# Two-layer block with attention, mLSTM, convolution and pooling branches, and FFN

A Trainium2 kernel in Tile, and a series of changes to it. Each change is traced through the code, then its result is given.

The kernel runs two layers over 512 main and 256 context tokens, holding the normalised, modulated input as a high and a low part in `UH` and `UL`, so that each large product is a few reduced-precision `PE` passes accumulated in PSUM. Most weights stream through a ring of five `raw` slots (layer 1 adds two, and four more before its FFN) and three `wh` slots; `split` writes the low part over the raw weights. Most other scratch comes from a software arena whose `Pool` objects hand out fixed byte ranges while the code is traced. Python generators, interleaved by `run` at given rates, set the code order of attention, gates, mLSTM heads, branches, FFN and the `mod_dve` modulation work. The framework adds the waits between engines for accesses to the same bytes, following that code order.

## The inputs

The reference program's inputs, by name, type and shape:

~~~text
x: float32 [1, 512, 1024]
c: float32 [1, 1024]
ctx: float32 [1, 256, 1024]
c_ctx: float32 [1024]
w_mod: float32 [2, 1024, 6144]
b_mod: float32 [2, 6144]
norm_g: float32 [2, 4, 1024]
w_in: float32 [2, 1024, 8976]
mlstm_qk_conv: float32 [2, 3, 1024]
mlstm_gate_bias: float32 [2, 4, 4]
pool_w: float32 [2, 4, 128, 128]
pool_scale: float32 [2, 512]
attn_sink: float32 [2, 8]
sconv_w: float32 [2, 3, 512]
w_branch: float32 [2, 4, 512, 1024]
w_out: float32 [2, 1024, 1024]
ffn_up: float32 [2, 1024, 5632]
ffn_conv: float32 [2, 3, 5632]
ffn_down: float32 [2, 2816, 1024]
~~~

## The kernel

This version passes the check below. Parts that the changes do not touch are left out, as marked.

~~~python
import math
from itertools import cycle
from contextlib import ExitStack
import concourse.bass as bass
import concourse.tile as tile
from concourse import mybir
from concourse.bass import ds, ts
from concourse._compat import with_exitstack
F32 = mybir.dt.float32
F32R = mybir.dt.float32r
AF = mybir.ActivationFunctionType
ALU = mybir.AluOpType
AX = mybir.AxisListType
PSUM = bass.MemoryType.PSUM
P = 128
ARENA = 121 * 256
RATE_GATES = (1, 1.2)
RATE_MOD = 0.25
FIRST_GATES = (9, 18)
GATE_STOPS = (8, 16)
KV_CUT = (512, 256)
EDGES = ((0, 3, 6, 9, 12, 15, 17, 22), (0, 4, 8, 12, 15, 18, 22))
DOWN_ROWS = (5, 4)
DOWN_AHEAD = (2, 1)
D = 1024
KC = 8
TX = 512
TC = 256
T = 768
NT = 6
HM = 4
DFF = 2816
NF = DFF // P
EPS = 1e-6
O_Q, O_K, O_V, O_O, O_G, O_P = 0, 512, 1024, 1536, 2048, 2064
O_AQ, O_AK, O_AV = 2576, 3088, 3216
# ... lines 37 to 66 left out
):
    nc = tc.nc
    PE, ACT, DVE, POOL = nc.tensor, nc.scalar, nc.vector, nc.gpsimd
    uid = [0]
    def nm(s):
        uid[0] += 1
        return f"{s}_{uid[0]}"
    def pool(name, side):
        return tc.alloc_tile_pool(name=nm(name), bufs=1, side=side)
    def t(p, shape, tag, dt=F32, bufs=1):
        return p.tile(shape, dt, tag=tag, name=nm(tag), bufs=bufs)
    class Arena:
        def __init__(self, base, words):
            self.base = base
            self.free = [[0, words, 0]]
            self.clock = 0
        def take(self, n, top=False):
# ... lines 84 to 118 left out
            return off, n
        def give(self, off, n):
            self.clock += 1
            self.free.append([off, n, self.clock])
            self.free.sort()
    class Pool:
        def __init__(self, top=False):
            self.tags = {}
            self.top = top
        def tile(self, shape, dt, tag, name=None, bufs=1):
            n = math.prod(shape[1:])
            slots = self.tags.setdefault(tag, [])
            if len(slots) < bufs:
                s = arena.take(n, self.top)
            else:
                s = slots.pop(0)
                assert s[1] >= n, tag
            slots.append(s)
            return at(name, shape, dt, arena.base + 4 * s[0])
        def place(self, tag):
            return arena.base + 4 * self.tags[tag][-1][0]
        def release(self, *tags):
            for tg in tags or list(self.tags):
                for s in self.tags.pop(tg):
                    arena.give(*s)
    RAW, WH = 5, 3
    words = 2 * KC * T + (RAW + WH) * 1024 + ARENA
    nc.alloc_sbuf_tensor("slab", [P, words], F32)
    base = nc.sbuf_base - 4 * words
    perm = pool("perm", "left")
    def at(name, shape, dt, off):
        return nc.alloc_sbuf_tensor_at(nm(name), shape, dt, offset=off).ap()
    UH = at("UH", [P, KC, T], F32R, base)
    UL = at("UL", [P, KC, T], F32R, base + 4 * KC * T)
    ring = base + 8 * KC * T
    arena = Arena(ring + 4096 * (RAW + WH), ARENA)
    slots = {
        "raw": [ring + 4096 * i for i in range(RAW)],
        "wh": [ring + 4096 * (RAW + i) for i in range(WH)],
    }
    def slot(kind):
        s = slots[kind].pop(0)
        slots[kind].append(s)
        return s
    def more_slots(raw):
        for _ in range(raw):
            slots["raw"].append(arena.base + 4 * arena.take(1024)[0])
    ps_ = {"mm": 2, "b2": 1, "b1": 2, "pool": tc.alloc_tile_pool(name="psum", bufs=1, space=PSUM)}
    def pst(tag, w):
        return ps_["pool"].tile([P, w], F32, tag=tag, name=nm(tag), bufs=ps_[tag])
    def mm():
        return pst("mm", 1024)
    def b2():
        return pst("b2", 1024)
    def b1():
        return pst("b1", 512)
    def small(tag, n, bufs):
        return perm.tile([P, n], F32, tag=tag, name=nm(tag), bufs=bufs)
# ... lines 177 to 209 left out
    low = [POOL]
    def split(raw):
        raw, off = raw
        h = at("wh", [P, 1024], F32R, slot("wh"))
        lo = at("wl", [P, 1024], F32R, off)
        ACT.copy(h, raw)
        low[0].tensor_sub(lo, raw, h.bitcast(F32))
        return h, lo
    def load(src, k):
        off = slot("raw")
        raw = at("raw", [P, 1024], F32, off)
        nc.sync.dma_start(raw.rearrange("p (k c) -> p k c", k=k), src)
        return raw, off
    ahead = {}
    def wcols(l, w, col):
        if (l, col) in ahead and w.tensor.name == w_in.tensor.name:
            return ahead.pop((l, col))
        return split(load(w[:, col : col + P].rearrange("(k p) c -> p k c", p=P), KC))
    def umap(part, q):
        a, b = {0: (0, TX), 1: (TX, T), None: (0, T)}[part]
        return [(UL if q else UH)[:, k, a:b] for k in range(KC)]
    def spans(hx, hc, cut=TX):
        return ([(0, c0, c0 + cut) for c0 in range(0, TX, cut)] if hx else []) + ([(1, TX, T)] if hc else [])
    def even(hc):
        return [(None, 0, T // 2), (None, T // 2, T)] if hc else [(0, 0, TX)]
    def wide(ps, hc):
        return ps[:, TX - T // 2 : TX + T // 2] if hc else ps
    def proj_steps(ps, wh, wl, uh, ul, n, off, sps, stops=(), parts=1):
        passes = []
        for c in range(parts):
# ... lines 240 to 250 left out
    def proj(*args):
        for _ in proj_steps(*args):
            pass
    def fm_steps(wts, ps, sps, stops=(), parts=1):
        u = [{sp[0]: umap(sp[0], q) for sp in sps} for q in range(2)]
        return proj_steps(ps, *wts, u[0], u[1], KC, lambda i: i * P, sps, stops, parts)
    def fm(l, w, col, hc, place=mm):
        wts = wcols(l, w, col)
        ps = wide(place(), hc)
        for _ in fm_steps(wts, ps, even(hc)):
            pass
        return ps
# ... lines 263 to 279 left out
    def params(l, q):
        prow = perm.tile([P, P], F32, tag="prow", name=nm("prow"), bufs=1)
# ... lines 282 to 288 left out
        pc = perm.tile([P, 120], F32, tag="pcol", name=nm("pcol"), bufs=2)
        DVE.tensor_copy(pc, ps[:, 0:120])
        sk = perm.tile([P, 8], F32, tag="sink", name=nm("sink"), bufs=2)
        q.dma_start(sk, attn_sink[l].partition_broadcast(P))
        return pc, sk
    def conv_params(l):
        fc = perm.tile([P, 132], F32, tag="fcol", name=nm("fcol"), bufs=2)
        fr = ffn_conv[l].rearrange("n (k q) -> (n k) q", q=P)
        for i in range(2):
            fro = perm.tile([66, P], F32, tag="prow", name=nm("frow"), bufs=1)
            nc.sync.dma_start(fro, fr[66 * i : 66 * (i + 1), :])
            ps = b1()
            PE.transpose(ps[:, 0:66], fro, ident[0:66, 0:66])
            DVE.tensor_copy(fc[:, 66 * i : 66 * (i + 1)], ps[:, 0:66])
        return fc
    pcs = {}
    halves = (slice(0, D // 2), slice(D // 2, D))
    mods = [perm.tile([P, 6, KC, 2], F32, tag="mod", name=nm("mod"), bufs=2) for _ in range(2)]
    def mod_finish(l, ch, row, md, ks=slice(0, KC)):
        pc = pcs[l][0]
        ps = b1()
        for k in range(KC)[ks]:
            PE.transpose(
                ps[:, 2 * k : 2 * k + 2],
                row[k // 4][0:2, (k % 4) * P : (k % 4 + 1) * P],
                ident[0:2, 0:2],
            )
        mc = mods[l][:, ch, ks]
        shape = [P, len(range(KC)[ks]), 2]
        DVE.tensor_tensor(
            mc,
            ps[:, 0:16].rearrange("p (k v) -> p k v", v=2)[:, ks],
            pc[:, ch * 8 : ch * 8 + 8][:, ks].unsqueeze(2).to_broadcast(shape),
            op=ALU.add,
        )
        if ch in (1, 4):
            g = pc[:, 48 + (0 if ch == 1 else 16) :][:, 0:8][:, ks]
            DVE.scalar_tensor_tensor(mc, mc, 1.0, g.unsqueeze(2).to_broadcast(shape), op0=ALU.add, op1=ALU.mult)
        elif ch in (2, 5):
            g = pc[:, 48 + (8 if ch == 2 else 24) :][:, 0:8]
            gc = md.tile([P, 2, KC], F32, tag="gc", name=nm("gc"), bufs=1)
            DVE.tensor_tensor(
                gc.rearrange("p v k -> p k v"), mc, g.unsqueeze(2).to_broadcast([P, KC, 2]), op=ALU.mult
            )
            ps2 = b1()
            PE.transpose(ps2[0:16, 0:P], gc.rearrange("p v k -> p (v k)"), ident)
            gr = md.tile([16, P], F32, tag="gr", name=nm("gr"), bufs=1)
            DVE.tensor_copy(gr, ps2[0:16, 0:P])
            nc.sync.dma_start(gdram[l, ch // 3].rearrange("v (k q) -> (v k) q", q=P), gr)
    def mod_dve(l, ch, md):
        vs = (0, 1) if (l == 0 or ch < 2) else (0,)
        row = []
        for hf in range(2):
            acc = {v: md.tile([P, 512], F32, tag=f"macc{v}", name=nm("macc"), bufs=1) for v in vs}
            for k2 in range(4):
                mr = md.tile([P, 2, 512], F32, tag="mraw", name=nm("mraw"), bufs=2)
                nc.sync.dma_start(
                    mr,
                    w_mod[l, k2 * 256 : (k2 + 1) * 256, ch * D + hf * 512 : ch * D + (hf + 1) * 512].rearrange(
                        "(k p) c -> p k c", p=P
                    ),
                )
                for kk in range(2):
                    k = 2 * k2 + kk
                    for v in vs:
                        if k == 0:
                            DVE.tensor_scalar(acc[v], mr[:, kk], sc[:, k, v : v + 1], None, op0=ALU.mult)
                        else:
                            DVE.scalar_tensor_tensor(
                                acc[v], mr[:, kk], sc[:, k, v : v + 1], acc[v], op0=ALU.mult, op1=ALU.add
                            )
                if k2 == 1:
                    yield
            ps = b1()
            hi = at("mh", [P, 2, 512], F32R, md.place("mraw"))
            for i, v in enumerate(vs):
                lo = at("ml", [P, 512], F32R, md.place(f"macc{v}"))
                ACT.copy(hi[:, v], acc[v])
                low[0].tensor_sub(lo, acc[v], hi[:, v].bitcast(F32))
                for m in (hi[:, v], lo):
                    PE.matmul(
                        ps[0:2, :],
                        lhsT=selr[:, v, :],
                        rhs=m,
                        start=i == 0 and m is not lo,
                        stop=i == len(vs) - 1 and m is lo,
                    )
            r = md.tile([2, 512], F32, tag="mrow", name=nm("mrow"), bufs=2)
            ACT.copy(r, ps[0:2, :])
            row.append(r)
            yield
        mod_finish(l, ch, row, md)
    def mod_load(tag, ch, hf, k2, md):
        mr = md.tile([P, 2, 512], F32, tag=tag, name=nm(tag), bufs=4)
        nc.sync.dma_start(
            mr,
            w_mod[0, k2 * 256 : (k2 + 1) * 256, ch * D + hf * 512 : ch * D + (hf + 1) * 512].rearrange(
                "(k p) c -> p k c", p=P
            ),
        )
        return mr
    def mod_row(ch, hf, ps, md):
        r = md.tile([2, 512], F32, tag=f"row{ch}", name=nm("mrow"), bufs=2)
        ACT.copy(r, ps[0:2, :])
        mod_finish(0, ch, {hf: r}, md, slice(4 * hf, 4 * hf + 4))
    def mod_first(ch, hf, md):
        acc = [md.tile([P, 512], F32, tag=f"macc{v}", name=nm("macc"), bufs=1) for v in range(2)]
        for k2 in range(4):
            mr = mod_load("mraw", ch, hf, k2, md)
            for kk in range(2):
                k = 2 * k2 + kk
                for v in range(2):
                    if k == 0:
# ... lines 402 to 408 left out
        for v in range(2):
            PE.matmul(ps[0:2, :], lhsT=sel[:, v, :], rhs=acc[v], start=v == 0, stop=v == 1)
        mod_row(ch, hf, ps, md)
        yield
    def mod_pe(ch, hf, md):
        ps = b1()
        for k2 in range(4):
            mr = mod_load("praw", ch, hf, k2, md)
            for kk in range(2):
                k = 2 * k2 + kk
                PE.matmul(ps[0:2, :], lhsT=sc[:, k, :], rhs=mr[:, kk], start=k == 0, stop=k == KC - 1)
            yield
        mod_row(ch, hf, ps, md)
    def square(np_, ss, src):
        sq = np_.tile([P, D // 2], F32, tag="sq", name=nm("sq"), bufs=2)
        ACT.activation(sq, src, AF.Square, scale=D**-0.5, accum_out=ss)
    def rstd(s0, s1):
        ms = small("ms", 1, 6)
        POOL.tensor_scalar(ms, s0, s1, EPS, op0=ALU.add, op1=ALU.add)
        r = small("rs", 1, 6)
        POOL.tensor_tensor(r, ms, mhalf, op=ALU.pow)
        return r
    def to_u(np_, l, which, j0, xns, ks=range(KC)):
        part = 0 if j0 < 4 else 1
        n = len(xns) * P
        o = j0 * P
        a, b = mods[l][:, 3 * which + 1], mods[l][:, 3 * which]
        for k in ks:
            ps = b1()
            for i, xn in enumerate(xns):
                PE.transpose(ps[:, i * P : (i + 1) * P], xn[:, k * P : (k + 1) * P], ident)
            tt = np_.tile([P, n], F32, tag="tt", name=nm("tt"), bufs=3)
            ACT.activation(
                tt, ps[:, 0:n], AF.Identity, scale=a[:, k, part : part + 1], bias=b[:, k, part : part + 1]
            )
            DVE.tensor_copy(UH[:, k, o : o + n], tt)
            DVE.tensor_sub(UL[:, k, o : o + n], tt, UH[:, k, o : o + n].bitcast(F32))
            yield
    def gains(np_, l, which, hc):
        gs = []
        for part in range(2 if hc else 1):
            g = np_.tile([P, D], F32, tag=f"gt{part}", name=nm("gt"), bufs=1)
            nc.sync.dma_start(g, gdram[l, which, part].partition_broadcast(P))
            gs.append(g)
        return gs
    def residual(np_, gs, j, y, src, v, dst, last):
        xr = np_.tile([P, D], F32, tag="xr", name=nm("xr"), bufs=2)
        nc.sync.dma_start(xr, src)
        s0 = small("ss", 2, 8)
        for i, h in enumerate(halves):
            square(np_, s0[:, i : i + 1], y[:, h])
            DVE.tensor_mul(v[:, h], y[:, h], gs[0 if j < 4 else 1][:, h])
        r = rstd(s0[:, 0:1], s0[:, 1:2])
        s1 = None if last else small("ss", 2, 8)
        for i, h in enumerate(halves):
            DVE.scalar_tensor_tensor(xr[:, h], v[:, h], r, xr[:, h], op0=ALU.mult, op1=ALU.add)
            if not last:
                square(np_, s1[:, i : i + 1], xr[:, h])
        nc.sync.dma_start(dst, xr)
        if not last:
            r = rstd(s1[:, 0:1], s1[:, 1:2])
            ACT.activation(v[:, halves[0]], xr[:, halves[0]], AF.Copy, scale=r)
            DVE.tensor_scalar(v[:, halves[1]], xr[:, halves[1]], r, None, op0=ALU.mult)
    def dwconv(dst, src, w, hc):
        n = T if hc else TX
        ACT.activation(dst[:, 0:n], src[:, 0:n], AF.Copy, scale=w[1])
        for a, b in ((0, TX),) + (((TX, T),) if hc else ()):
            DVE.scalar_tensor_tensor(
                dst[:, a + 1 : b], src[:, a : b - 1], w[0], dst[:, a + 1 : b], op0=ALU.mult, op1=ALU.add
            )
            DVE.scalar_tensor_tensor(
                dst[:, a : b - 1], src[:, a + 1 : b], w[2], dst[:, a : b - 1], op0=ALU.mult, op1=ALU.add
            )
    def gate_prep(l, gp, cols):
        graw = t(gp, [P, KC, 16], "graw")
        nc.sync.dma_start(graw, w_in[l][:, O_G : O_G + 16].rearrange("(k p) c -> p k c", p=P))
        gh = t(gp, [P, KC, 100], "gh", F32R)
        gl = t(gp, [P, KC, 100], "gl", F32R)
        POOL.memset(gh.bitcast(F32), 0.0)
        POOL.memset(gl.bitcast(F32), 0.0)
        brow = t(gp, [1, 100], "brow")
        POOL.memset(brow, 0.0)
        ones = t(gp, [1, 256], "ones")
        POOL.memset(ones, 1.0)
        for i, q in enumerate((0, 2, 1, 3)):
            s = graw[:, :, 4 * q : 4 * q + 4]
            ACT.copy(gh[:, :, 32 * i : 32 * i + 4], s)
            DVE.tensor_sub(gl[:, :, 32 * i : 32 * i + 4], s, gh[:, :, 32 * i : 32 * i + 4].bitcast(F32))
            nc.sync.dma_start(brow[:, 32 * i : 32 * i + 4], gate_bias[l, q : q + 1, :])
        ps = mm()
        for c0 in range(0, T, 256):
            PE.matmul(ps[0:100, c0 : c0 + 256], lhsT=brow, rhs=ones, start=True, stop=False)
            for pi, (w, u) in enumerate(((gh, UH), (gh, UL), (gl, UH))):
                for k in range(KC):
                    PE.matmul(
                        ps[0:100, c0 : c0 + 256],
                        lhsT=w[:, k, :],
                        rhs=u[:, k, c0 : c0 + 256],
                        start=False,
                        stop=pi == 2 and k == KC - 1,
                    )
        R = 36
        def row(tag, n=T):
            return gp.tile([R, n], F32, tag=tag, name=nm(tag), bufs=1)
        ig, lf = row("ig"), row("lf")
        for dst, p0 in ((ig, 0), (lf, 64)):
            POOL.memset(dst, 0.0)
            DVE.tensor_copy(dst[0:4, 0:TC], ps[32 * (p0 > 0) : 32 * (p0 > 0) + 4, TX:T])
            DVE.tensor_copy(dst[0:4, TC:T], ps[32 * (p0 > 0) : 32 * (p0 > 0) + 4, 0:TX])
            DVE.tensor_copy(dst[32:36, :], ps[64 + 32 * (p0 > 0) : 68 + 32 * (p0 > 0), 0:T][:, ::-1])
        t1 = row("t1")
        DVE.scalar_tensor_tensor(t1, lf, -1.0, lf, op0=ALU.mult, op1=ALU.max)
        ACT.activation(t1, t1, AF.Exp, scale=-1.0)
        ACT.activation(t1, t1, AF.Ln, bias=one[0:R])
        DVE.scalar_tensor_tensor(lf, lf, 0.0, t1, op0=ALU.min, op1=ALU.subtract)
        m = row("m")
        DVE.tensor_tensor_scan(m, lf, ig, 0.0, op0=ALU.add, op1=ALU.max)
        keep = row("t1")
        POOL.memset(keep, 1.0)
        POOL.memset(keep[:, 0:T:P], 0.0)
        b = row("b")
        DVE.tensor_tensor_scan(b, keep, lf, 0.0, op0=ALU.mult, op1=ALU.add)
        cs = row("ig2")
        DVE.tensor_sub(cs, ig, b)
        rr = b
        DVE.tensor_sub(rr, b, m)
        mp = row("mp", NT)
        POOL.memset(mp[:, 0:1], 0.0)
        DVE.tensor_copy(mp[:, 1:NT], m[:, P - 1 : T - 1 : P])
        stg = row("stg", 1544)
        dcy = row("dcy", 8)
        POOL.memset(dcy, 0.0)
        DVE.tensor_tensor(dcy[:, 0:NT], rr[:, P - 1 : T : P], mp, op=ALU.add)
        ACT.activation(stg[:, 1536:1544], dcy, AF.Exp)
        def natural(dst, src, fn):
            fn(dst[0:4, TX:T], src[0:4, 0:TC], lnc[0:4])
            fn(dst[0:4, 0:TX], src[0:4, TC:T], lnc[0:4])
            fn(dst[32:36, 0:T][:, ::-1], src[32:36, 0:T], lnc[32:36])
        POOL.memset(stg[:, 0:1536], 0.0)
        natural(stg[:, 0:T], rr, lambda o, i, b: DVE.tensor_copy(o, i))
        v3 = lambda a: a.rearrange("p (c t) -> p c t", t=P)
        t2 = row("ig")
        DVE.tensor_tensor(v3(t2), v3(rr), mp.unsqueeze(2).to_broadcast([R, NT, P]), op=ALU.add)
        natural(stg[:, T : 2 * T], t2, lambda o, i, b: ACT.activation(o, i, AF.Exp, bias=b))
        nc.sync.dma_start(rows_d[l][0:4, :], stg[0:4, :])
        nc.sync.dma_start(rows_d[l][4:8, :], stg[32:36, :])
        nat = []
        for i in range(3):
            n_ = row(f"nat{i}")
            POOL.memset(n_, 0.0)
            nat.append(n_)
        natural(nat[0], cs, lambda o, i, b: DVE.tensor_scalar(o, i, b, None, op0=ALU.add))
        t3 = row("lf")
# ... lines 562 to 575 left out
    def att_prep(l, ap):
        rope = t(ap, [P, 2, TX], "rope")
        mask = t(ap, [P, 768], "mask")
        nc.scalar.dma_start(rope, k_rope)
        (nc.sync if l == 0 else nc.scalar).dma_start(mask, k_mask)
        kh = [t(ap, [P, T], f"kh{g}", F32R) for g in range(2)]
        kl = [t(ap, [P, T], f"kl{g}", F32R) for g in range(2)]
        vv = t(ap, [P, NT, 2, P], "vv", F32R)
        return rope, mask, kh, kl, vv
    def attention(l, ap, pools, kept, ys, pc, sk, mid):
        hc = l == 0
        rope, mask, kh, kl, vv = kept
        def roped(ps, hcx):
            n = T if hcx else TX
            q = ap.tile([P, T], F32, tag="qraw", name=nm("qraw"), bufs=2)
            ACT.copy(q[:, 0:n], ps[:, 0:n])
            pr = b1()
            PE.matmul(pr, lhsT=rotm, rhs=q[:, 0:TX], start=True, stop=True)
            tmp = ap.tile([P, TX], F32, tag="rtmp", name=nm("rtmp"), bufs=1)
            DVE.tensor_mul(tmp, pr, rope[:, 1])
            DVE.tensor_mul(q[:, 0:TX], q[:, 0:TX], rope[:, 0])
            DVE.tensor_add(q[:, 0:TX], q[:, 0:TX], tmp)
            return q
# ... lines 599 to 607 left out
        v = ap.tile([P, T], F32, tag="qraw", name=nm("qraw"), bufs=2)
# ... lines 609 to 619 left out
        for jq in range(4):
            q = roped(psq.pop() if psq else fm(l, w_in[l], O_AQ + jq * P, hc), hc)
            n = T if hc else TX
            X = bp.tile([P, 2, T], F32R, tag="X", name=nm("X"), bufs=2)
# ... lines 624 to 630 left out
            for i in range(6 if hc else 4):
                pt = bp.tile([P, 2, 648], F32, tag="pt", name=nm("pt"), bufs=2)
# ... lines 633 to 675 left out
                def finish(i=i, jq=jq, g=g, kts=kts, pt=pt):
                    av = b1()
                    last = None
                    def times(k0, kk, ph, pl):
                        for r in (ph, pl):
                            for a, kt in enumerate(kk):
                                PE.matmul(
                                    av[:, 0:256],
                                    lhsT=vv[:, kt, g, :],
                                    rhs=r[:, a * 256 : a * 256 + 256],
                                    start=k0 + a == 0 and r is ph,
                                    stop=k0 + a == len(kts) - 1 and r is pl,
                                )
                    for k0 in range(0, len(kts), 2):
# ... lines 690 to 699 left out
                        ph = bp.tile([P, 512], F32R, tag="ph", name=nm("ph"), bufs=2)
                        pl = bp.tile([P, 512], F32R, tag="pl", name=nm("pl"), bufs=2)
# ... lines 702 to 708 left out
                    lo = bp.tile([64, 256], F32, tag="avl", name=nm("avl"), bufs=1)
                    ACT.copy(lo, av[64:128, 0:256])
                    yr = bp.tile([P, P], F32, tag="yr", name=nm("yr"), bufs=2)
# ... lines 712 to 722 left out
    def mlstm_head(l, h, cols, pc, ml, ct, hml):
# ... lines 724 to 726 left out
        def conv_silu(col, f, tag, c):
            w = T if c else TX
            ps = fm(l, w_in[l], col, c)
            cv = ct.tile([P, T], F32, tag="ct", name=nm("cv"), bufs=2)
            dwconv(cv, ps, [pc[:, 80 + 8 * i + f :][:, 0:1] for i in range(3)], c)
            th = ct.tile([P, T], F32, tag="ct", name=nm("th"), bufs=2)
            ACT.activation(th[:, 0:w], cv[:, 0:w], AF.Tanh, scale=0.5)
            o = ml.tile([P, T], F32, tag=tag, name=nm(tag), bufs=1)
            DVE.scalar_tensor_tensor(o[:, 0:w], th[:, 0:w], 1.0, cv[:, 0:w], op0=ALU.add, op1=ALU.mult)
            return o
        def colap(q, j, d):
            return cols[:, j // 3, (j % 3) * 108 + q * 36 + 32 * d + h :][:, 0:1]
        k2 = conv_silu(O_K + h * P, 4 + h, "k2", True)
        ps = fm(l, w_in[l], O_V + h * P, True)
        vs = ct.tile([P, T], F32, tag="ct", name=nm("vs"), bufs=2)
        ACT.copy(vs, ps[:, 0:T])
        v1 = ml.tile([P, NT, 130], F32, tag="v1", name=nm("v1"), bufs=1)
# ... lines 744 to 749 left out
        kw = [ml.tile([P, NT, P], F32, tag=f"kw{d}", name=nm("kw"), bufs=1) for d in range(2)]
# ... lines 751 to 760 left out
        E = []
        ibs = []
        for d in range(2):
            rb = ml.tile([P, T], F32, tag="rb", name=nm("rb"), bufs=1)
            nc.sync.dma_start(rb, rows_d[l][4 * d + h, 0:T].partition_broadcast(P))
            e = ml.tile([P, NT, P], F32, tag=f"E{d}", name=nm("E"), bufs=1)
# ... lines 767 to 796 left out
        hs = ml.tile([P, NT, P], F32, tag="hs", name=nm("hs"), bufs=1)
        for d in range(2):
            order = [4, 5, 0, 1, 2, 3] if d == 0 else [5, 4, 3, 2, 1, 0]
            ib = ml.tile([P, 776], F32, tag="ib", name=nm("ib"), bufs=1)
            nc.sync.dma_start(ib, rows_d[l][4 * d + h, T : T + 776].partition_broadcast(P))
            C = [None]
            for a in range(2):
# ... lines 804 to 807 left out
                for i, j in enumerate(js):
                    ci = 3 * a + i
                    cn = ml.tile([P, 129], F32, tag="C", name=nm("C"), bufs=6)
# ... lines 811 to 822 left out
            qs = ml.tile([P, T], F32, tag="qs", name=nm("qs"), bufs=1)
            POOL.tensor_mul(qs[:, 0:n], q2[:, 0:n], ib[:, 0:n])
            yield
            A = b2()
# ... lines 827 to 833 left out
            for a in range(2):
# ... lines 835 to 849 left out
                else:
                    hb = ml.tile([P, 3, P], F32, tag="rb", name=nm("hb"), bufs=1)
# ... lines 852 to 855 left out
        th = ct.tile([P, T], F32, tag="ct", name=nm("th3"), bufs=2)
        ACT.activation(th[:, 0:n], ps[:, 0:n], AF.Tanh, scale=0.5)
        ph = b2()
        for j in range(njs):
            PE.transpose(ph[:, j * P : (j + 1) * P], hs[:, j], ident)
        DVE.scalar_tensor_tensor(hml[h][:, 0:n], th[:, 0:n], 1.0, ph[:, 0:n], op0=ALU.add, op1=ALU.mult)
        yield
    def new_ys(yp, hc):
        w = T if hc else TX
        both = [[yp.tile([P, w], F32R, tag=f"y{q}", name=nm("ys"), bufs=4) for _ in range(4)] for q in range(2)]
        views = lambda a, b: [[y[:, a:b] for y in ys] for ys in both]
        return {0: views(0, TX), 1: views(TX, T) if hc else None, None: both}
    def put_ys(ys, f, src, hc):
        for part, (a, b) in enumerate(((0, TX), (TX, T))):
            if part == 1 and not hc:
                continue
            h, lo = ys[part][0][f], ys[part][1][f]
            ACT.copy(h, src[:, a:b])
            DVE.tensor_sub(lo, src[:, a:b], h.bitcast(F32))
    def gate_tile(l, nb, f, p, stops=()):
        n = T if l == 0 else TX
        wts = wcols(l, w_in[l], O_BG + nb * D + f * P)
        pg = wide(mm(), l == 0)
        yield from fm_steps(wts, pg, even(l == 0), stops)
        th = p.tile([P, T], F32, tag="th", name=nm("bth"), bufs=2 if l == 0 else 4)
        ACT.activation(th[:, 0:n], pg[:, 0:n], AF.Tanh, scale=0.5)
        yield th
    def early_gates(l, nbs, p):
        n = T if l == 0 else TX
        for nb in nbs:
            for f in range(8):
                for th in gate_tile(l, nb, f, p, GATE_STOPS):
                    if th is None:
                        yield
                nc.sync.dma_start(gates_d[l][nb * 8 + f, :, 0:n], th[:, 0:n])
                yield
    def merge(l, nb, ys, acc, ct, first, kept, last=False):
        hc = l == 0
        places = cycle((mm, mm, b2) if last else (mm,))
        n = T if hc else TX
        yh, yl = ({p: y and y[q] for p, y in ys.items()} for q in range(2))
        for f in range(8):
            if kept:
                th = ct.tile([P, T], F32, tag="th", name=nm("bth"), bufs=2 if hc else 4)
# ... lines 900 to 921 left out
    def sconv_branch(l, ys, pc, ct):
        hc = l == 0
        n = T if hc else TX
        for f in range(4):
            pss = []
            for o in (O_S10, O_S11, O_S9):
                ps = fm(l, w_in[l], o + f * P, hc)
                if o == O_S10:
                    z = ct.tile([P, T], F32, tag="pd", name=nm("z"))
                    ACT.copy(z[:, 0:n], ps[:, 0:n])
                elif o == O_S11:
                    DVE.tensor_mul(z[:, 0:n], ps[:, 0:n], z[:, 0:n])
                    cv = ct.tile([P, T], F32, tag="sa", name=nm("zc"))
# ... lines 935 to 939 left out
    def pool_branch(l, ys, pc, ct):
        hc = l == 0
        n = T if hc else TX
        WD = 816
        for g in range(4):
            ps = fm(l, w_in[l], O_P + g * P, hc)
            pd = ct.tile([P, WD], F32, tag="pd", name=nm("pd"))
# ... lines 947 to 953 left out
            s = ct.tile([P, WD], F32, tag="sa", name=nm("s"))
            DVE.tensor_add(s[:, 1:wd], pd[:, 0 : wd - 1], pd[:, 1:wd])
            a, b = 1, wd
            for q in range(g):
                d = 1 << q
                s2 = ct.tile([P, WD], F32, tag=("sb", "sa")[q % 2], name=nm("s"))
                DVE.tensor_add(s2[:, a + d : b - d], s[:, a : b - 2 * d], s[:, a + 2 * d : b])
                s, a, b = s2, a + d, b - d
            iv = ct.tile([P, T], F32, tag="th", name=nm("iv"), bufs=2 if hc else 4)
# ... lines 963 to 966 left out
            def ending(g=g, iv=iv):
                pw = ct.tile([P, P], F32, tag="pw", name=nm("pw"), bufs=1)
                nc.sync.dma_start(pw, pool_w[l, g])
                yb = ct.tile([P, T], F32, tag=("sb", "sa")[g % 2], name=nm("yb"))
                for i, w in ((0, TX), (TX, TC)) if hc else ((0, TX),):
                    py = b1()
                    PE.matmul(py[:, 0:w], lhsT=pw, rhs=iv[:, i : i + w], start=True, stop=True)
                    ACT.activation(yb[:, i : i + w], py[:, 0:w], AF.Copy, scale=pc[:, 116 + g : 117 + g])
                put_ys(ys, g, yb, hc)
# ... lines 976 to 980 left out
        yield
    def run(*gens):
        live = [[g, r, 0.0] for g, r in gens]
        while live:
            for g in list(live):
                g[2] += g[1]
                while g[2] >= 1:
                    g[2] -= 1
                    try:
                        next(g[0])
                    except StopIteration:
                        live.remove(g)
                        break
    def seq(*gens):
        for g in gens:
            yield from g
    def xsrc(l, j):
        if l == 0:
            return x[0, j * P : (j + 1) * P, :] if j < 4 else ctx_in[0, (j - 4) * P : (j - 3) * P, :]
        return x2d[j * P : (j + 1) * P, :]
    n0 = Pool()
    xts = []
    def load_x(j):
        xt = n0.tile([P, D], F32, tag="x0" if j < 4 else "x1", name=nm("x0"), bufs=4)
        xts.append(xt)
        if j < 4:
            nc.sync.dma_start(xt, xsrc(0, j))
    def first(j):
        xt = xts[j]
        sq = n0.tile([P, D], F32, tag="sq", name=nm("sq"), bufs=1)
        ss = small("ss", 2, 8)
        ACT.activation(sq, xt, AF.Square, scale=D**-0.5, accum_out=ss[:, 0:1])
        r = rstd(ss[:, 0:1], 0.0)
        if j < 2:
            ACT.activation(xt, xt, AF.Copy, scale=r)
        else:
            DVE.tensor_scalar(xt, xt, r, None, op0=ALU.mult)
    def firsts():
        for j in range(4):
            yield
            load_x(j)
            first(j)
        for col in (O_AK, O_AV, O_AQ):
            ahead[0, col] = wcols(0, w_in[0], col)
        for j in (4, 5):
            load_x(j)
    pcs[0] = params(0, nc.scalar)
    for hf in range(2):
        run((mod_first(1, hf, n0), 1), (mod_pe(0, hf, n0), 1), (firsts() if hf == 0 else iter(()), 1))
        list(to_u(n0, 0, 0, 0, xts[0:4], range(4 * hf, 4 * hf + 4)))
    n0.release(*[tg for tg in n0.tags if tg not in ("x1", "sq", "tt")])
    def late():
        for j in (4, 5):
            nc.sync.dma_start(xts[j], xsrc(0, j))
            yield
        for j in (4, 5):
            first(j)
            yield
        yield from to_u(n0, 0, 0, 4, xts[4:6])
        n0.release()
    late = late()
    rotm = t(perm, [P, P], "rotm")
    nc.sync.dma_start(rotm, k_rot)
    for l in range(2):
        low[0] = POOL
        if l == 1:
            more_slots(raw=2)
        hc = l == 0
        njs = NT if hc else 4
        n = T if hc else TX
        pc, sk = pcs[l]
        yp = Pool(l == 0)
        cols = t(yp, [P, 2, 324], "cols")
# ... lines 1054 to 1058 left out
        pools = []
        att = attention(l, ap, pools, kept, ys, pc, sk, late)
        gates = early_gates(l, (2, 0, 3), ap)
        for g in (att, prep) + (gates,) * FIRST_GATES[l]:
            next(g)
        list(prep)
        gp.release()
        bp = Pool()
        pools.append(bp)
        side = [(gates, RATE_GATES[l])]
        if l == 0:
            side.append((seq(*[mod_dve(0, ch, bp) for ch in (2, 4, 3, 5)]), RATE_MOD))
        run((att, 1), *side)
        bp.release()
        ap.release()
        low[0] = DVE
        mg = Pool()
        acc = [t(mg, [P, n], f"acc{f}") for f in range(8)]
        for tg in ("pd", "sa", "sb"):
            t(mg, [P, 816], tg)
        hml = [t(mg, [P, n], f"hml{f}") for f in range(4)]
        ml = Pool()
        def fills():
            yield from merge(l, 2, ys, acc, mg, True, True)
            y2 = new_ys(yp, hc)
            yield from sconv_branch(l, y2, pc, mg)
            yield from merge(l, 3, y2, acc, mg, False, True)
            y3 = new_ys(yp, hc)
            yield from pool_branch(l, y3, pc, mg)
            yield from merge(l, 1, y3, acc, mg, False, False)
        mp = Pool()
        y4 = {}
        def heads():
            for h in range(4):
                yield from mlstm_head(l, h, cols, pc, ml, mg, hml)
            ml.release()
            y4.update(new_ys(mp, hc))
            for f in range(4):
                put_ys(y4, f, hml[f], hc)
                yield
        run((heads(), 1), (fills(), 1))
        yp.release()
        mg.release("ct", "pd", "sa", "sb", "pw", *[f"hml{f}" for f in range(4)])
        wr = Pool()
        def rows(wr, w, k, bufs):
            raw, _ = load(w[k * P : (k + 1) * P, :].unsqueeze(1), 1)
            h = wr.tile([P, 1024], F32R, tag="wrh", name=nm("wrh"), bufs=bufs)
            lo = wr.tile([P, 1024], F32R, tag="wrl", name=nm("wrl"), bufs=bufs)
            ACT.copy(h, raw)
            low[0].tensor_sub(lo, raw, h.bitcast(F32))
            return h, lo
        fc = conv_params(l)
        ws = []
        if not hc:
            UH, UL = (at("U1", [P, KC, TX], F32R, base + 4 * KC * TX * i) for i in range(2))
            arena.give(-(RAW + WH) * 1024 - 2 * KC * TC, 2 * KC * TC)
        for k, _ in enumerate(merge(l, 0, y4, acc, mg, False, True, True)):
            if k < 6:
                ws.append(rows(wr, w_out[l], k, KC))
        mg.release("th")
        mp.release()
        ws += [rows(wr, w_out[l], k, KC) for k in range(len(ws), KC)]
# ... lines 1121 to 1150 left out
        def up_pair(f):
# ... lines 1152 to 1157 left out
            for q in range(2):
                ps = pss.pop(0) if pss else fm(l, ffn_up[l], cols[q], hc, lambda: next(ring)())
                cvt = fp.tile([P, T], F32, tag="cv", name=nm("fcv"), bufs=3)
# ... lines 1161 to 1164 left out
            ah = wr.tile([P, n], F32R, tag="ah", name=nm("ah"), bufs=5)
            al = wr.tile([P, n], F32R, tag="al", name=nm("al"), bufs=5)
# ... lines 1167 to 1169 left out
        def down(av, ws, j, ps, i0, i1, hs=(halves,)):
            for hh in hs:
                for i in range(i0, i1):
                    for pi, (q, r) in enumerate(((0, 0), (0, 1), (1, 0))):
                        for h in hh:
                            PE.matmul(
                                ps[:, h],
                                lhsT=av[i][q][:, j * P : (j + 1) * P],
                                rhs=ws[i][r][:, h],
                                start=pi == 0 and i == 0,
                                stop=pi == 2 and i == len(av) - 1,
                            )
        def ffn():
            edges = EDGES[l]
            pairs = [up_pair(0)]
            for g in range(len(edges) - 1):
                lo, hi = edges[g], edges[g + 1]
                while len(pairs) < hi:
                    pairs.append(up_pair(len(pairs)))
                    yield
                ws = [rows(wr, ffn_down[l], f, DOWN_ROWS[l]) for f in range(lo, hi)]
                if hi < NF:
                    pairs.append(up_pair(hi))
                    yield
                if hi == NF:
                    break
                for j in range(njs):
                    ps = next(ring)()
                    down(pairs[lo:hi], ws, j, ps, 0, hi - lo)
                    if g == 0:
                        ACT.copy(y[j], ps)
                    else:
                        DVE.tensor_add(y[j], ps, y[j])
                yield
            ffn.last = (pairs[lo:hi], ws)
        if l == 0:
            pcs[1] = params(1, nc.sync)
            up = ffn()
            for _ in range(2):
                next(up)
            run((up, 1), (seq(*[mod_dve(1, ch, fp) for ch in (1, 0, 2, 4, 3, 5)]), 1))
        else:
            run((ffn(), 1))
        fp.release()
        np_ = Pool()
        av, ws = ffn.last
        gs = gains(np_, l, 1, hc)
        late = iter(())
        pss = []
        for j in range(DOWN_AHEAD[l]):
            pss.append(next(ring)())
            down(av, ws, j, pss[j], 0, len(av) - 1)
        for j in range(njs):
            end = j == njs - 1
            if j < DOWN_AHEAD[l]:
                down(av, ws, j, pss[j], len(av) - 1, len(av))
            else:
                pss.append(next(ring)())
                down(av, ws, j, pss[j], 0, len(av), [halves[0:1], halves[1:2]] if end else [halves])
            if j % 2 == 0:
                list(late)
# ... lines 1231 to 1236 left out
        if l == 0:
            def ending(np_, yb, late):
                yield from late
                np_.release()
                yb.release()
# ... lines 1242 to 1251 left out
_INS = [
# ... lines 1253 to 1272 left out
_OUTS = [((1, 512, 1024), "float32")]
# ... lines 1274 to 1300 left out
def kernel(**inputs):
# ... lines 1302 to 1309 left out
    for name, a in src:
        a = _np.ascontiguousarray(a)
        arrays[name] = a
        args.append(nc.dram_tensor(name, a.shape, _mybir.dt.from_np(a.dtype), kind="ExternalInput").ap())
    for i, (shape, dtype) in enumerate(_OUTS):
        dt = _mybir.dt.from_np(_np.dtype(dtype))
        args.append(nc.dram_tensor(f"out_{i}_dram", shape, dt, kind="ExternalOutput").ap())
# ... lines 1317 to 1322 left out
~~~

## The check

Each version is built for the chip and then run in the instruction-level simulator with its race detector on. The run must end, and the outputs must be finite and agree with the reference within bounds. A version can fail by a data race (a PSUM bank conflict among them), a semaphore race, a deadlock, NaN or inf, wrong values, a read of memory that it has not written, or a refusal by the build. The simulator fills memory that was never written with NaN and refuses most reads of bytes that still belong to an earlier tile. Tile gives a tile its slot at its first write; tiles of one tag take their slots in the order in which the code first writes them, while other ready work may be reordered; a deadlock over slots is found when the kernel is built.

## Change 1, to the kernel above

This one passes the check and is taken as given; a later change starts from it.

~~~diff
--- before.py
+++ after.py
@@ -15,7 +15,8 @@
 P = 128
 ARENA = 121 * 256
 RATE_GATES = (1, 1.2)
-RATE_MOD = 0.25
+RATE_MOD = 0.1
+RATE_MID = 0.55
 FIRST_GATES = (9, 18)
 GATE_STOPS = (8, 16)
 KV_CUT = (512, 256)
@@ -141,6 +142,19 @@
             for tg in tags or list(self.tags):
                 for s in self.tags.pop(tg):
                     arena.give(*s)
+    class Scratch:
+        def __init__(self, **places):
+            self.places = places
+            self.last = {}
+        def tile(self, shape, dt, tag, name=None, bufs=1):
+            if tag in self.places:
+                self.last[tag] = self.places[tag].pop(0)
+                self.places[tag].append(self.last[tag])
+            else:
+                self.last[tag] = slot("raw")
+            return at(name, shape, dt, self.last[tag])
+        def place(self, tag):
+            return self.last[tag]
     RAW, WH = 5, 3
     words = 2 * KC * T + (RAW + WH) * 1024 + ARENA
     nc.alloc_sbuf_tensor("slab", [P, words], F32)
@@ -484,12 +498,12 @@
         nc.sync.dma_start(graw, w_in[l][:, O_G : O_G + 16].rearrange("(k p) c -> p k c", p=P))
         gh = t(gp, [P, KC, 100], "gh", F32R)
         gl = t(gp, [P, KC, 100], "gl", F32R)
-        POOL.memset(gh.bitcast(F32), 0.0)
-        POOL.memset(gl.bitcast(F32), 0.0)
+        DVE.memset(gh.bitcast(F32), 0.0)
+        DVE.memset(gl.bitcast(F32), 0.0)
         brow = t(gp, [1, 100], "brow")
-        POOL.memset(brow, 0.0)
+        DVE.memset(brow, 0.0)
         ones = t(gp, [1, 256], "ones")
-        POOL.memset(ones, 1.0)
+        DVE.memset(ones, 1.0)
         for i, q in enumerate((0, 2, 1, 3)):
             s = graw[:, :, 4 * q : 4 * q + 4]
             ACT.copy(gh[:, :, 32 * i : 32 * i + 4], s)
@@ -512,7 +526,7 @@
             return gp.tile([R, n], F32, tag=tag, name=nm(tag), bufs=1)
         ig, lf = row("ig"), row("lf")
         for dst, p0 in ((ig, 0), (lf, 64)):
-            POOL.memset(dst, 0.0)
+            DVE.memset(dst, 0.0)
             DVE.tensor_copy(dst[0:4, 0:TC], ps[32 * (p0 > 0) : 32 * (p0 > 0) + 4, TX:T])
             DVE.tensor_copy(dst[0:4, TC:T], ps[32 * (p0 > 0) : 32 * (p0 > 0) + 4, 0:TX])
             DVE.tensor_copy(dst[32:36, :], ps[64 + 32 * (p0 > 0) : 68 + 32 * (p0 > 0), 0:T][:, ::-1])
@@ -524,8 +538,8 @@
         m = row("m")
         DVE.tensor_tensor_scan(m, lf, ig, 0.0, op0=ALU.add, op1=ALU.max)
         keep = row("t1")
-        POOL.memset(keep, 1.0)
-        POOL.memset(keep[:, 0:T:P], 0.0)
+        DVE.memset(keep, 1.0)
+        DVE.memset(keep[:, 0:T:P], 0.0)
         b = row("b")
         DVE.tensor_tensor_scan(b, keep, lf, 0.0, op0=ALU.mult, op1=ALU.add)
         cs = row("ig2")
@@ -533,11 +547,11 @@
         rr = b
         DVE.tensor_sub(rr, b, m)
         mp = row("mp", NT)
-        POOL.memset(mp[:, 0:1], 0.0)
+        DVE.memset(mp[:, 0:1], 0.0)
         DVE.tensor_copy(mp[:, 1:NT], m[:, P - 1 : T - 1 : P])
         stg = row("stg", 1544)
         dcy = row("dcy", 8)
-        POOL.memset(dcy, 0.0)
+        DVE.memset(dcy, 0.0)
         DVE.tensor_tensor(dcy[:, 0:NT], rr[:, P - 1 : T : P], mp, op=ALU.add)
         ACT.activation(stg[:, 1536:1544], dcy, AF.Exp)
         def natural(dst, src, fn):
@@ -1042,7 +1056,7 @@
     rotm = t(perm, [P, P], "rotm")
     nc.sync.dma_start(rotm, k_rot)
     for l in range(2):
-        low[0] = POOL
+        low[0] = DVE
         if l == 1:
             more_slots(raw=2)
         hc = l == 0
@@ -1067,11 +1081,10 @@
         pools.append(bp)
         side = [(gates, RATE_GATES[l])]
         if l == 0:
-            side.append((seq(*[mod_dve(0, ch, bp) for ch in (2, 4, 3, 5)]), RATE_MOD))
+            side.append((mod_dve(0, 2, bp), RATE_MOD))
         run((att, 1), *side)
         bp.release()
         ap.release()
-        low[0] = DVE
         mg = Pool()
         acc = [t(mg, [P, n], f"acc{f}") for f in range(8)]
         for tg in ("pd", "sa", "sb"):
@@ -1090,13 +1103,21 @@
         y4 = {}
         def heads():
             for h in range(4):
+                if h == 2:
+                    list(mids)
                 yield from mlstm_head(l, h, cols, pc, ml, mg, hml)
             ml.release()
             y4.update(new_ys(mp, hc))
             for f in range(4):
                 put_ys(y4, f, hml[f], hc)
                 yield
-        run((heads(), 1), (fills(), 1))
+        mids = iter(())
+        if l == 0:
+            tmp = Scratch(
+                macc0=[mg.place("hml2")], macc1=[mg.place("hml3")], mrow=[mg.place("sb"), mg.place("hml2")]
+            )
+            mids = seq(*[mod_dve(0, ch, tmp) for ch in (4, 3)])
+        run((heads(), 1), (fills(), 1), (mids, RATE_MID))
         yp.release()
         mg.release("ct", "pd", "sa", "sb", "pw", *[f"hml{f}" for f in range(4)])
         wr = Pool()
@@ -1207,7 +1228,7 @@
             up = ffn()
             for _ in range(2):
                 next(up)
-            run((up, 1), (seq(*[mod_dve(1, ch, fp) for ch in (1, 0, 2, 4, 3, 5)]), 1))
+            run((up, 1), (seq(mod_dve(0, 5, fp), *[mod_dve(1, ch, fp) for ch in (1, 0, 2, 4, 3, 5)]), 1.3))
         else:
             run((ffn(), 1))
         fp.release()
~~~

## Change 2, on top of change 1

~~~diff
--- before.py
+++ after.py
@@ -498,12 +498,12 @@
         nc.sync.dma_start(graw, w_in[l][:, O_G : O_G + 16].rearrange("(k p) c -> p k c", p=P))
         gh = t(gp, [P, KC, 100], "gh", F32R)
         gl = t(gp, [P, KC, 100], "gl", F32R)
-        DVE.memset(gh.bitcast(F32), 0.0)
-        DVE.memset(gl.bitcast(F32), 0.0)
+        POOL.memset(gh.bitcast(F32), 0.0)
+        POOL.memset(gl.bitcast(F32), 0.0)
         brow = t(gp, [1, 100], "brow")
-        DVE.memset(brow, 0.0)
+        POOL.memset(brow, 0.0)
         ones = t(gp, [1, 256], "ones")
-        DVE.memset(ones, 1.0)
+        POOL.memset(ones, 1.0)
         for i, q in enumerate((0, 2, 1, 3)):
             s = graw[:, :, 4 * q : 4 * q + 4]
             ACT.copy(gh[:, :, 32 * i : 32 * i + 4], s)
@@ -526,7 +526,7 @@
             return gp.tile([R, n], F32, tag=tag, name=nm(tag), bufs=1)
         ig, lf = row("ig"), row("lf")
         for dst, p0 in ((ig, 0), (lf, 64)):
-            DVE.memset(dst, 0.0)
+            POOL.memset(dst, 0.0)
             DVE.tensor_copy(dst[0:4, 0:TC], ps[32 * (p0 > 0) : 32 * (p0 > 0) + 4, TX:T])
             DVE.tensor_copy(dst[0:4, TC:T], ps[32 * (p0 > 0) : 32 * (p0 > 0) + 4, 0:TX])
             DVE.tensor_copy(dst[32:36, :], ps[64 + 32 * (p0 > 0) : 68 + 32 * (p0 > 0), 0:T][:, ::-1])
@@ -538,8 +538,8 @@
         m = row("m")
         DVE.tensor_tensor_scan(m, lf, ig, 0.0, op0=ALU.add, op1=ALU.max)
         keep = row("t1")
-        DVE.memset(keep, 1.0)
-        DVE.memset(keep[:, 0:T:P], 0.0)
+        POOL.memset(keep, 1.0)
+        POOL.memset(keep[:, 0:T:P], 0.0)
         b = row("b")
         DVE.tensor_tensor_scan(b, keep, lf, 0.0, op0=ALU.mult, op1=ALU.add)
         cs = row("ig2")
@@ -547,11 +547,11 @@
         rr = b
         DVE.tensor_sub(rr, b, m)
         mp = row("mp", NT)
-        DVE.memset(mp[:, 0:1], 0.0)
+        POOL.memset(mp[:, 0:1], 0.0)
         DVE.tensor_copy(mp[:, 1:NT], m[:, P - 1 : T - 1 : P])
         stg = row("stg", 1544)
         dcy = row("dcy", 8)
-        DVE.memset(dcy, 0.0)
+        POOL.memset(dcy, 0.0)
         DVE.tensor_tensor(dcy[:, 0:NT], rr[:, P - 1 : T : P], mp, op=ALU.add)
         ACT.activation(stg[:, 1536:1544], dcy, AF.Exp)
         def natural(dst, src, fn):
@@ -1228,7 +1228,7 @@
             up = ffn()
             for _ in range(2):
                 next(up)
-            run((up, 1), (seq(mod_dve(0, 5, fp), *[mod_dve(1, ch, fp) for ch in (1, 0, 2, 4, 3, 5)]), 1.3))
+            run((up, 1), (seq(*[mod_dve(1, ch, fp) for ch in (1, 0, 2, 4, 3, 5)]), 1))
         else:
             run((ffn(), 1))
         fp.release()
~~~

This change returns `gate_prep`'s memsets from `DVE` to `POOL`, takes `mod_dve(0, 5, fp)` out of the sequence beside layer 0's `ffn()`, and sets that sequence's rate to 1. Two things are to be checked: whether each `POOL` memset in `gate_prep` is ordered before the partial writes to its tile, and whether `gdram[0, 1]` is written before `gains(np_, l, 1, hc)` reads it in layer 0.

`POOL.memset(gh.bitcast(F32), 0.0)` covers all 100 columns, and `ACT.copy` then rewrites four at each `32 * i`; `gl`, `brow` and the row tiles are filled by `DVE`, `ACT`, `POOL` or a DMA in the same way. The framework makes each later write that overlaps the memset's bytes wait for the memset; the copy into `mp` writes other columns than its memset, and the later `DVE` read of all of `mp` waits for that memset. The Trainium skill's GPSIMD page says that a Pool instruction completes only when its writes have landed for all eight cores. The two memsets of `keep` both run on `POOL`, each core on its own 16 partitions. This place holds.

`gdram[0, 1]` is written in `mod_finish`'s `ch in (2, 5)` branch with `l` = 0 and `ch` = 5. The version it starts from reached that through `mod_dve(0, 5, fp)`, which the diff removes. `mod_dve(0, 2, bp)` writes `gdram[0, 0]`, `mids` runs chunks 4 and 3, which skip that branch, and the remaining sequence has `l` = 1. In layer 0, `gains(np_, l, 1, hc)` loads `gdram[0, 1, 0]` and `gdram[0, 1, 1]`, broadcast to 128 partitions. Memory never written holds NaN, so every element of those loads is NaN.

Verdict: it produces NaN or inf.

Result: the version produced NaN or inf.

~~~text
NonfiniteError: gdram_95 has 131072 nan elements, 100%
~~~

## Change 3, to the kernel above

~~~diff
--- before.py
+++ after.py
@@ -364,7 +364,7 @@
             for i, v in enumerate(vs):
                 lo = at("ml", [P, 512], F32R, md.place(f"macc{v}"))
                 ACT.copy(hi[:, v], acc[v])
-                low[0].tensor_sub(lo, acc[v], hi[:, v].bitcast(F32))
+                POOL.tensor_sub(lo, acc[v], hi[:, v].bitcast(F32))
                 for m in (hi[:, v], lo):
                     PE.matmul(
                         ps[0:2, :],
@@ -378,6 +378,67 @@
             row.append(r)
             yield
         mod_finish(l, ch, row, md)
+    def mod_ring(l, jobs):
+        off = slots["raw"].pop()
+        pc = pcs[l][0]
+        for ch, v in jobs:
+            for hf in range(2):
+                ks = slice(4 * hf, 4 * hf + 4)
+                acc = at("macc", [P, 512], F32, off)
+                for k2 in range(4):
+                    raw, _ = load(
+                        w_mod[l, k2 * 256 : (k2 + 1) * 256, ch * D + hf * 512 : ch * D + (hf + 1) * 512].rearrange(
+                            "(k p) c -> p k c", p=P
+                        ),
+                        2,
+                    )
+                    for kk in range(2):
+                        k = 2 * k2 + kk
+                        w = raw[:, kk * 512 : (kk + 1) * 512]
+                        if k == 0:
+                            DVE.tensor_scalar(acc, w, sc[:, k, v : v + 1], None, op0=ALU.mult)
+                        else:
+                            DVE.scalar_tensor_tensor(acc, w, sc[:, k, v : v + 1], acc, op0=ALU.mult, op1=ALU.add)
+                    if k2 == 1:
+                        yield
+                yield
+                hi = at("mh", [P, 512], F32R, slot("raw"))
+                lo = at("ml", [P, 512], F32R, off)
+                ACT.copy(hi, acc)
+                POOL.tensor_sub(lo, acc, hi.bitcast(F32))
+                ps = b1()
+                for m in (hi, lo):
+                    PE.matmul(ps[0:2, :], lhsT=selr[:, 0, :], rhs=m, start=m is hi, stop=m is lo)
+                row = at("mrow", [2, 512], F32, off + 2048)
+                ACT.copy(row, ps[0:2, :])
+                yield
+                ps = b1()
+                for k in range(4):
+                    PE.transpose(ps[:, 2 * k : 2 * k + 2], row[:, k * P : (k + 1) * P], ident[0:2, 0:2])
+                mc = mods[l][:, ch, ks, v : v + 1]
+                DVE.tensor_tensor(
+                    mc,
+                    ps[:, 0:8].rearrange("p (k v) -> p k v", v=2)[:, :, 0:1],
+                    pc[:, ch * 8 : ch * 8 + 8][:, ks].unsqueeze(2),
+                    op=ALU.add,
+                )
+                if ch in (1, 4):
+                    g = pc[:, 48 + (0 if ch == 1 else 16) :][:, 0:8][:, ks].unsqueeze(2)
+                    DVE.scalar_tensor_tensor(mc, mc, 1.0, g, op0=ALU.add, op1=ALU.mult)
+            if ch in (2, 5):
+                gc = at("gc", [P, KC], F32, off)
+                DVE.tensor_tensor(
+                    gc.unsqueeze(2),
+                    mods[l][:, ch, :, v : v + 1],
+                    pc[:, 48 + (8 if ch == 2 else 24) :][:, 0:8].unsqueeze(2),
+                    op=ALU.mult,
+                )
+                ps = b1()
+                PE.transpose(ps[0:KC, 0:P], gc, ident)
+                gr = at("gr", [KC, P], F32, off + 2048)
+                DVE.tensor_copy(gr, ps[0:KC, 0:P])
+                nc.sync.dma_start(gdram[l, ch // 3, v].rearrange("(k q) -> k q", q=P), gr)
+        slots["raw"].append(off)
     def mod_load(tag, ch, hf, k2, md):
         mr = md.tile([P, 2, 512], F32, tag=tag, name=nm(tag), bufs=4)
         nc.sync.dma_start(
@@ -428,7 +489,7 @@
         r = small("rs", 1, 6)
         POOL.tensor_tensor(r, ms, mhalf, op=ALU.pow)
         return r
-    def to_u(np_, l, which, j0, xns, ks=range(KC)):
+    def to_u(np_, l, which, j0, xns, ks=range(KC), inplace=None):
         part = 0 if j0 < 4 else 1
         n = len(xns) * P
         o = j0 * P
@@ -437,12 +498,15 @@
             ps = b1()
             for i, xn in enumerate(xns):
                 PE.transpose(ps[:, i * P : (i + 1) * P], xn[:, k * P : (k + 1) * P], ident)
-            tt = np_.tile([P, n], F32, tag="tt", name=nm("tt"), bufs=3)
-            ACT.activation(
-                tt, ps[:, 0:n], AF.Identity, scale=a[:, k, part : part + 1], bias=b[:, k, part : part + 1]
-            )
-            DVE.tensor_copy(UH[:, k, o : o + n], tt)
-            DVE.tensor_sub(UL[:, k, o : o + n], tt, UH[:, k, o : o + n].bitcast(F32))
+            src, uh, ul = ps[:, 0:n], UH[:, k, o : o + n], UL[:, k, o : o + n]
+            if inplace is None:
+                tt = np_.tile([P, n], F32, tag="tt", name=nm("tt"), bufs=3)
+            else:
+                tt = inplace[:, j0 : j0 + len(xns), k * P : (k + 1) * P]
+                src, uh, ul = (z.rearrange("p (j t) -> p j t", t=P) for z in (src, uh, ul))
+            ACT.activation(tt, src, AF.Identity, scale=a[:, k, part : part + 1], bias=b[:, k, part : part + 1])
+            DVE.tensor_copy(uh, tt)
+            DVE.tensor_sub(ul, tt, uh.bitcast(F32))
             yield
     def gains(np_, l, which, hc):
         gs = []
@@ -877,7 +941,7 @@
         wts = wcols(l, w_in[l], O_BG + nb * D + f * P)
         pg = wide(mm(), l == 0)
         yield from fm_steps(wts, pg, even(l == 0), stops)
-        th = p.tile([P, T], F32, tag="th", name=nm("bth"), bufs=2 if l == 0 else 4)
+        th = p.tile([P, n], F32, tag="th", name=nm("bth"), bufs=2 if l == 0 else 4)
         ACT.activation(th[:, 0:n], pg[:, 0:n], AF.Tanh, scale=0.5)
         yield th
     def early_gates(l, nbs, p):
~~~

This change defines `mod_ring`, gives `to_u` an `inplace` option, fixes `mod_dve`'s subtraction on `POOL`, and allocates `gate_tile`'s `th` with `n` columns instead of `T`. Two things are to be checked: whether every `th` slot is wide enough for each later tile and read of that tag, and whether `POOL.tensor_sub` in `mod_dve` finishes with `acc[v]` and `hi` before their bytes are reused.

In layer 0 `n` equals `T`, so `gate_tile` asks for 768 words as it did. In layer 1 it asks for 512, and it writes `th[:, 0:n]`, which is the whole tile, and hands the tile on, while `early_gates` stores `th[:, 0:n]`: 512 columns each. In `mg` the tag is also used by `merge` and by `iv`, at `T` columns. There `fills()` starts with `merge(l, 2, ys, acc, mg, True, True)`, whose eight kept tiles create all four slots at 768 words. Later requests of 512 or 768 both satisfy `assert s[1] >= n`.

In `mod_dve`, `lo` lies on `acc[v]`, 512 words over the same 512, so each element replaces only itself; `hi` lies in the last `mraw` slot. All operands are in SBUF, which Pool can reach. The matmuls read `lo`, the next `DVE.tensor_scalar(acc[v], ...)` overwrites its bytes, and the second `mraw` load after it overwrites those of `hi`, so the framework makes each wait for `POOL.tensor_sub`. By the Trainium skill's GPSIMD page, completion covers drained reads and landed writes on all cores.

The diff calls `mod_ring` nowhere, and `inplace=None` keeps `to_u`'s `tt` tile and its three operations.

Verdict: it passes the check.

Result: the version passed the check.

## Change 4, to the kernel above

~~~diff
--- before.py
+++ after.py
@@ -15,7 +15,8 @@
 P = 128
 ARENA = 121 * 256
 RATE_GATES = (1, 1.2)
-RATE_MOD = 0.25
+RATE_MOD = 0.1
+RATE_MID = 0.55
 FIRST_GATES = (9, 18)
 GATE_STOPS = (8, 16)
 KV_CUT = (512, 256)
@@ -1067,11 +1068,10 @@
         pools.append(bp)
         side = [(gates, RATE_GATES[l])]
         if l == 0:
-            side.append((seq(*[mod_dve(0, ch, bp) for ch in (2, 4, 3, 5)]), RATE_MOD))
+            side.append((mod_dve(0, 2, bp), RATE_MOD))
         run((att, 1), *side)
         bp.release()
         ap.release()
-        low[0] = DVE
         mg = Pool()
         acc = [t(mg, [P, n], f"acc{f}") for f in range(8)]
         for tg in ("pd", "sa", "sb"):
@@ -1207,7 +1207,7 @@
             up = ffn()
             for _ in range(2):
                 next(up)
-            run((up, 1), (seq(*[mod_dve(1, ch, fp) for ch in (1, 0, 2, 4, 3, 5)]), 1))
+            run((up, 1), (seq(mod_dve(0, 5, fp), *[mod_dve(1, ch, fp) for ch in (1, 0, 2, 4, 3, 5)]), 1.3))
         else:
             run((ffn(), 1))
         fp.release()
~~~

This change keeps only chunk 2 of `mod_dve` beside layer 0's attention, adds chunk 5 beside `ffn()` at rate 1.3, defines `RATE_MID`, and removes the later `low[0] = DVE`. Two things are to be checked: whether the `POOL` subtractions in `split` and `rows` write each `lo` before its matmuls read it, and whether `mods[0]` chunks 3 and 4 are written before `to_u` reads them.

With the later assignment gone, `low[0]` stays `POOL` through the whole layer. In `split`, `ACT.copy(h, raw)` comes first, then `low[0].tensor_sub(lo, raw, h.bitcast(F32))`, with `lo` on `raw`'s 1024 words so that each element replaces itself; in `rows`, `lo` is its own `wrl` tile. All operands are in SBUF, as Pool needs. The matmuls read `lo`, so the framework makes them wait for the subtraction. This place holds.

`mod_finish` writes `mods[l][:, ch, ks]`, all or half of one chunk per call. For layer 0 the calls that stay are `mod_first(1, hf, n0)`, `mod_pe(0, hf, n0)` and `mod_dve(0, 2, bp)`, and the diff adds `mod_dve(0, 5, fp)`: chunks 1, 0, 2 and 5. Chunks 4 and 3 were in the `seq` it cuts, and nothing uses the new `RATE_MID`. For the FFN input `which` is 1, so `to_u` takes `a` from chunk 4 and `b` from chunk 3. Its `ACT.activation` at `k` = 0 reads scale and bias columns that no write reached.

Verdict: it reads memory that it has not written, or goes out of bounds.

Result: the version read memory that it had not written, or went out of bounds.

~~~text
RuntimeError: Attempt to read data for sbuf tensor mod_16_100 (id: 20) accessed memory that's uninitialized
~~~
